# A change to a kernel

A Trainium2 kernel in raw Bass. Each change is traced through the code before it is run; then its result is given, and at the end why.

## The inputs

From the reference program:

~~~python
D_MODEL = 1024
BATCH = 1
SEQ = 256
DEPTH = 1
DEC_BATCH = 8
DEC_SEQ = 4
PAST_LEN = 2048
PAGE_SIZE = 128
GDN_HEADS = 8
GDN_DK = 128
GDN_DV = 128
GDN_CONV = 4
GDN_CHUNK = 64
QK_W = GDN_HEADS * GDN_DK
V_W = GDN_HEADS * GDN_DV
QKV_W = 2 * QK_W + V_W
CONF_DIM = D_MODEL
CONF_WIDTH = 31
MEM_LEN = 256
XA_HEADS = 4
XA_DH = D_MODEL // XA_HEADS
N_EXPERTS = 32
TOP_K = 4
D_FF = D_MODEL
SWIGLU_ALPHA = 1.702
SWIGLU_LIMIT = 7.0
SPLITS = (QKV_W, QKV_W + V_W, QKV_W + V_W + GDN_HEADS, QKV_W + V_W + 2 * GDN_HEADS,
          QKV_W + V_W + 2 * GDN_HEADS + 2 * CONF_DIM)
N_IN = SPLITS[-1] + 2 * D_MODEL
kernel_name = "hybrid_gdn_conformer_memxattn_moe_step"
~~~

The reference program's inputs, by name, type and shape:

~~~text
x_prompt: float32 [1, 256, 1024]
x_sample: float32 [8, 4, 1024]
mem_prompt: float32 [1, 256, 1024]
state_gdn: float32 [1, 8, 8, 128, 128]
state_gdn_conv: float32 [1, 8, 3, 3072]
state_conf_conv: float32 [1, 8, 30, 1024]
cache_mem_k: float32 [1, 8, 256, 4, 256]
cache_mem_v: float32 [1, 8, 256, 4, 256]
norm_mix: float32 [1, 1024]
w_in: float32 [1, 1024, 8208]
gdn_conv_w: float32 [1, 4, 3072]
gdn_a_log: float32 [1, 8]
gdn_dt_bias: float32 [1, 8]
gdn_norm: float32 [1, 128]
gdn_o: float32 [1, 1024, 1024]
conf_conv_w: float32 [1, 31, 1024]
conf_conv_b: float32 [1, 1024]
conf_ln_g: float32 [1, 1024]
conf_ln_b: float32 [1, 1024]
conf_pw2: float32 [1, 1024, 1024]
conf_pw2_b: float32 [1, 1024]
w_out: float32 [1, 1024, 1024]
norm_xa: float32 [1, 1024]
norm_mem: float32 [1, 1024]
xa_q: float32 [1, 1024, 1024]
xa_kv: float32 [1, 1024, 2048]
xa_o: float32 [1, 1024, 1024]
norm_ffn: float32 [1, 1024]
router_w: float32 [1, 1024, 32]
router_b: float32 [1, 32]
moe_w1: float32 [1, 32, 1024, 2048]
moe_b1: float32 [1, 32, 2048]
moe_w2: float32 [1, 32, 1024, 1024]
moe_b2: float32 [1, 32, 1024]
norm_final: float32 [1024]
~~~

## The kernel

This version passes the check below. Parts that the changes do not touch are left out, as marked.

~~~python
from contextlib import ExitStack
import concourse.bass as bass
from concourse import mybir
F32 = mybir.dt.float32
I32 = mybir.dt.int32
BF16 = mybir.dt.bfloat16
ALU = mybir.AluOpType
ACT = mybir.ActivationFunctionType
AX = mybir.AxisListType.X
P = 128
D = 1024
KC = D // P
SEQ, NB, DT = 256, 8, 4
NS = NB * DT
T = SEQ + NS
TT = (T + P - 1) // P
TROWS = [P, P, NS]
# ... lines 18 to 27 left out
E, TOPK = 32, 4
FC = D // P
CAP = 64
LEVELS = 7
RING = 12
PCOL = 256
EPI = 12
def build(nc, d):
    with ExitStack() as ctx:
        def sb(name, shape, dt=F32):
            return ctx.enter_context(nc.sbuf_tensor(name, shape, dt))
        def sem(name):
            return ctx.enter_context(nc.semaphore(name))
        bank = [ctx.enter_context(nc.psum_tensor(f"bank{i}", [P, 512], F32)) for i in range(8)]
        ident = sb("ident", [P, P])
        ones = sb("ones", [P, P])
# ... lines 44 to 56 left out
        ring = sb("ring", [P, RING, 2048])
        xT = sb("xT", [P, KC, T])
        hT = sb("hT", [P, KC, T])
        arena = sb("arena", [P, 19200])
        SC = sb("SC", [P, 3, T])
# ... lines 62 to 69 left out
        def at(off, *shape):
            n = 1
            for s in shape:
                n *= s
            v = arena[:, off:off + n]
            if len(shape) == 2:
                return v.rearrange("p (a b) -> p a b", a=shape[0])
            if len(shape) == 3:
                return v.rearrange("p (a b c) -> p a b c", a=shape[0], b=shape[1])
            return v
# ... lines 80 to 95 left out
        def vec(name, k):
            return prm[:, VEC[name] + k:VEC[name] + k + 1]
# ... lines 98 to 145 left out
        def dense(n):
            return ring[:, SLOT[n], :].rearrange("p (k n) -> p k n", k=KC)
        def wide(n):
            return ring[:, SLOT[n], :].rearrange("p (k n) -> p k n", k=2)
        w_here = [sem(f"w_here{i}") for i in range(RING)]
        w_free = sem("w_free")
        AHEAD = 2
        ahead_here = [sem(f"ahead_here{i}") for i in range(AHEAD)]
        ld_par, ld_conf, ld_gdn, ld_small = [sem(f"ld_{n}") for n in ("par", "conf", "gdn", "small")]
        ld_x0, ld_x1, ld_x2, ld_gain = [sem(f"ld_{n}") for n in ("x0", "x1", "x2", "gain")]
        rows_squared, diag_made, inv_spread, mix_made, mean_clear = [
            sem(n) for n in ["rows_squared", "diag_made", "inv_spread", "mix_made", "mean_clear"]]
        ld_mem, ld_state, masks_made, pads_made, tr_done, proj_done = [
            sem(n) for n in ["ld_mem", "ld_state", "masks_made", "pads_made", "tr_done", "proj_done"]]
        sq_made, sq_used, root_in, root_made, norm_made, act_self = [
            sem(n) for n in ["sq_made", "sq_used", "root_in", "root_made", "norm_made", "act_self"]]
        dve_self, pool_self, sig_made, acc_made, ab_done, ab_dve = [
            sem(n) for n in ["dve_self", "pool_self", "sig_made", "acc_made", "ab_done", "ab_dve"]]
        ab_act, g_pe, g_dve, g_act, g_pool, st_out = [
            sem(n) for n in ["ab_act", "g_pe", "g_dve", "g_act", "g_pool", "st_out"]]
        fill_done, ld_ab, sqm_made, sqv_made = [sem(n) for n in ["fill_done", "ld_ab", "sqm_made", "sqv_made"]]
        fill_free = [sem(f"fill_free{i}") for i in range(2)]
        kk_made = sem("kk_made")
        stores, conf_tail_made, taps_made, conf_made, conv_made = [
            sem(n) for n in ["stores", "conf_tail_made", "taps_made", "conf_made", "conv_made"]]
        centred, scaled, silu_made, st_conf_rows = [
            sem(n) for n in ["centred", "scaled", "silu_made", "st_conf_rows"]]
        st_gdn_rows, l2_read, gl_made, banks_clear, gc_done = [
            sem(n) for n in ["st_gdn_rows", "l2_read", "gl_made", "banks_clear", "gc_done"]]
        gc_read, o_made, scores_done, max_made, exp_made = [
            sem(n) for n in ["gc_read", "o_made", "scores_done", "max_made", "exp_made"]]
        probs_made, pt_done, pt_made, xo_done, xo_made, s_scores = [
            sem(n) for n in ["probs_made", "pt_done", "pt_made", "xo_done", "xo_made", "s_scores"]]
        v_used, chosen_made, counts_done, rounds_made = [
            sem(n) for n in ["v_used", "chosen_made", "counts_done", "rounds_made"]]
        p_made, xg_done, xg_evac, gate_made, sigm_made, act_made = [
            sem(n) for n in ["p_made", "xg_done", "xg_evac", "gate_made", "sigm_made", "act_made"]]
        scat_done, scat_add, ex_self, ex_pe, ex_dve, ex_actv = [
            sem(n) for n in ["scat_done", "scat_add", "ex_self", "ex_pe", "ex_dve", "ex_actv"]]
        b1_made, which_made, hi_made, gates_made, gates_T_done, gates_T_made, b2_done = [
            sem(n) for n in ["b1_made", "which_made", "hi_made", "gates_made", "gates_T_done", "gates_T_made", "b2_done"]]
# ... lines 187 to 194 stand in the diff
        tail_clear, pad_clear, xq_pad_made, xo_rows_made, xo_turned = [
            sem(n) for n in ["tail_clear", "pad_clear", "xq_pad_made", "xo_rows_made", "xo_turned"]]
        l2_done, l2_inv = [sem(n) for n in ["l2_done", "l2_inv"]]
        gained, mean_in, mean_root, inv_made, tok_turned, lo_made, y_turned, y_dve, y_act = [
            sem(n) for n in ["gained", "mean_in", "mean_root", "inv_made", "tok_turned", "lo_made", "y_turned", "y_dve", "y_act"]]
        tr_free = [sem(f"tr_free{i}") for i in range(2)]
        proj_free = [sem(f"proj_free{i}") for i in range(4)]
        def chain(eng, s):
# ... lines 203 to 211 left out
        for t in range(TT):
            for half in range(2):
                r = TROWS[t]
                in_jobs.append((f"x{t}", [(st_x[0:r, t, P * (4 * half + i):P * (4 * half + i + 1)], r) for i in range(4)],
                                xT[:, 4 * half:4 * half + 4, P * t:P * t + r], (4, r)))
# ... lines 217 to 230 left out
        row_sq, mean_sq = ring[:, 8, 0:D], SC[:, 2, 0:TT]
        inv_diag = SC[:, 0:2, :].rearrange("p a b -> p (a b)")[:, 0:TT * P].rearrange("p (t n) -> p t n", t=TT)
        conf_tail = at(A_SA + QC * P + QC * 27, KC, CM + NS)
        gdn_tail = at(A_SA + QC * P, QC, GM + NB * GM)
        conf_rows = at(A_Z, D)
# ... lines 236 to 299 left out
        tap_rows = [ring[:, 7, NS * CW * i:NS * CW * (i + 1)].rearrange("p (n j) -> p n j", j=CW) for i in range(2)]
        conf_sum = [SC[:, i, 0:SEQ] for i in range(2)]
        var_sq = [ring[:, 7, T * i:T * (i + 1)] for i in range(7)] + [SC[:, 0, :]]
# ... lines 303 to 313 left out
        mem_rows = ring[:, 5, :].rearrange("p (a b) -> p a b", a=2)
        mem_sq = [ring[:, 5, ML * i:ML * (i + 1)] for i in range(KC)]
        memT = ring[:, 6, :].rearrange("p (a b) -> p a b", a=KC)
        mem_k, mem_v = mem_rows, ring[:, 7, :].rearrange("p (a b) -> p a b", a=2)
# ... lines 318 to 326 left out
        tok_hi, tok_lo = half(0, TT, D), half(1536, TT, D)
# ... lines 328 to 332 left out
        inv_norm = at(3772, 3)
# ... lines 334 to 338 left out
        ident_b, slot_pair = half(3940, P), at(4004, 2 * CAP)
        gates_hl = half(4132, TT * E, 2)
        hot_in, hot_out = half(4228, TT, CAP), half(4324, TT, 2 * CAP)
        gate_sel, gate_parts, gate_slot = half(4516, TT, 2), at(4520, 2), at(4522, 1)
        xg = at(4608, KC, CAP)
        gate_, lin_, sig_, act_ = [at(5120 + 512 * i, 512) for i in range(4)]
        act_T = at(7168, 4, P)
        y_hi, y_lo = half(7680, 512), half(7936, 512)
        hot_T = [half(8192 + 144 * i, T) for i in range(2)]
        pick_b1, which = half(8480, CAP), at(8512, E)
        sc_flat, mask_flat = SC.rearrange("p a b -> p (a b)"), level_mask.rearrange("p a b -> p (a b)")
        ex_xg = sc_flat[:, 0:KC * CAP].rearrange("p (a b) -> p a b", a=KC)
        ex_cg = sc_flat[:, KC * CAP:KC * CAP + T]
        ex_y = sg.rearrange("p a b -> p (a b)")[:, 0:512]
        ex_pg = mask_flat[:, 0:TT * 2 * CAP].rearrange("p (a b) -> p a b", a=TT)
        ex_onehot = mask_flat[:, 384:576].bitcast(BF16).rearrange("p (a b) -> p a b", a=TT)
        b2_rows = at(17920, D)[0:E]
        gates_T = wide_rows.rearrange("p a b -> p (a b)")[0:E, 0:T]
        ahead = at(8704, 2 * AHEAD, 2048)
        b1_f, b1_rows = at(14848, 2 * D)[0:3 * E], half(16896, 2 * D)
# ... lines 359 to 364 stand in the diff
                eng.wait_ge(conv_made, n + 1)
            elif n < SIG_Z:
                eng.wait_ge(conf_tail_made, n - SIG_GLU + 1)
            elif n < SIG_LN:
                fill_left(eng, ("z", n - SIG_Z))
            else:
                eng.wait_ge(silu_made, n - SIG_LN + 1)
        XPE = {"gather": 1, "hidden": 2, "turned": 3, "gates": 4, "output": 5, "scatter": 6}
        XDVE = {"onehot": 2, "pg": 3, "xg": 5, "gate": 6, "act": 9, "act_T": 10, "cg": 11, "y": 12, "add": 13}
# ... lines 374 to 376 left out
        def ahead_of(e, i):
            return isinstance(e, int) and e == 1 and i < 2 * AHEAD
        def at_least(eng, s, v):
            if not isinstance(v, int) or v > 0:
                eng.wait_ge(s, v)
        def place_of(e, i):
            return PAIRS[i if isinstance(e, int) and e == 0 else (i - AHEAD) % len(PAIRS)]
        def w_slot(e, i):
            return place_of(e, i // 2)[i % 2]
        def w_count(e, i):
            before = BASE[place_of(e, i // 2)[0]]
            if i // 2 < AHEAD and not (isinstance(e, int) and e == 0):
# ... lines 389 to 392 left out
        def load_rounds(eng, e):
            return eng.value_load(rounds[0:1, 0, bass.ds(e, 1)], min_val=0, max_val=(T - 1) // CAP)
        def rounds_so_far(eng, e):
            return eng.value_load(rounds[0:1, 1, bass.ds(e, 1)], min_val=0, max_val=E * (T - 1) // CAP)
# ... lines 397 to 405 left out
        def level_cols(l):
            return slice(0, P * (TT if l == 1 else 2))
        def step(eng, s, steps, h, name):
            eng.wait_ge(s, len(steps) * h + steps.index(name) + 1)
        tile_cols = [slice(0, P), slice(P, 2 * P), slice(2 * P, T)]
# ... lines 411 to 426 left out
        def _(pe):
# ... lines 428 to 440 left out
            sq = [0]
            def sum_squares(b, n=KC, cols_=T, lag=0):
                for k in range(n):
                    pe.wait_ge(sq_made, sq[0] + 1)
                    mm(bank[b][:, 0:cols_], ones[:, :], SC[:, sq[0] % 2, 0:cols_],
                       start=(k == 0), stop=(k == n - 1)).then_inc(sq_used, 1)
# ... lines 447 to 454 left out
            def project_half(job, n, half, rhs, gained_from=None):
                if job >= 4:
                    job_left(pe, job - 4)
                for k in range(KC):
                    if gained_from is not None:
                        pe.wait_ge(gained, gained_from + k + 1)
# ... lines 461 to 463 left out
            def sum_square(k):
                pe.wait_ge(sq_made, sq[0] + 1)
                mm(bank[6][:, 0:T], ones[:, :], SC[:, sq[0] % 2, 0:T],
                   start=(k == 0), stop=(k == KC - 1)).then_inc(sq_used, 1)
# ... lines 468 to 476 left out
            def token_sum(k, start):
                pe.wait_ge(sq_made, sq[0] + 1)
                for t in range(TT):
                    last = mm(bank[6][0:TROWS[t], E * TT + t:E * TT + t + 1], SC[:, sq[0] % 2, tile_cols[t]], ones[:, 0:1],
                              start=start and t == 0, stop=(k == KC - 1), skip_group_check=True)
                last.then_inc(sq_used, 1)
                sq[0] += 1
# ... lines 484 to 612 left out
            def l2_sum(n, rows, b):
                pe.wait_ge(sq_made, sq[0] + 1)
                i = n % H
                mm(bank[b][rows, 0:T], pick[:, 2 * H - 1 - i:2 * H - 1 - i + H], SC[:, sq[0] % 2, :],
                   start=(i == 0), stop=(i == H - 1)).then_inc(sq_used, 1)
                sq[0] += 1
            def l2_spread(n, sel, rows, b, read):
                if read is not None:
                    pe.wait_ge(l2_read, read)
                mm(bank[b][:, 0:T], sel[rows], SC[rows, 2, :], start=True, stop=True).then_inc(l2_done, 1)
# ... lines 623 to 872 left out
            def router_chunk(k):
                pe.wait_ge(gained, KC + k + 1)
# ... lines 875 to 905 left out
            def turn_gates():
                pe.wait_ge(gates_made, 1)
                for t in range(TT):
                    last = tp(bank[3][0:E, P * t:P * t + TROWS[t]], gates_[0:TROWS[t], t, :], ident[0:TROWS[t], 0:TROWS[t]])
                last.then_inc(gates_T_done, 1)
            def output_bias(c):
                if c == 0:
                    pe.wait_ge(gates_T_made, 1)
                    pe.wait_ge(ld_b2, 16)
                if c >= 4:
                    pe.wait_ge(b2_added, c - 3)
                mm(bank[SCATTER[c % 4]][:, 0:T], b2_rows[:, P * c:P * (c + 1)], gates_T, start=True, stop=True).then_inc(b2_done, 1)
            def gather(hot, signal, first=False):
                for n, part in enumerate((tok_hi, tok_lo)):
                    if first:
                        pe.wait_ge(lo_made if n else hi_made, 2 * TT)
                    for k in range(KC):
                        for t in range(TT):
                            last = mm(bank[0][:, CAP * k:CAP * (k + 1)], part[:, t, 2 * P * (k // 2) + k % 2:2 * P * (k // 2 + 1):2],
                                      hot[:, t, 0:CAP],
                                      start=(n == 0 and k == 0 and t == 0), stop=(n == 1 and k == KC - 1 and t == TT - 1),
                                      skip_group_check=True)
                last.then_inc(signal, 1)
            def half_of(b, n):
                return bank[b][CAP * n:CAP * (n + 1), :]
            def hidden_bias():
                for q in range(4):
                    last = mm(half_of(1 + q // 2, q % 2), pick_b1, b1_rows[:, 512 * q:512 * (q + 1)],
                              start=True, stop=False, skip_group_check=True)
                return last
            def hidden(e, k, x, quarters=range(4)):
                w_wait(e, k)
                rows = ahead[:, k, :] if ahead_of(e, k) else ring[:, w_slot(e, k), :]
                for q in quarters:
                    last = mm(half_of(1 + q // 2, q % 2), x[:, k, :], rows[:, 512 * q:512 * (q + 1)],
                              start=False, stop=(k == KC - 1), skip_group_check=True)
# ... lines 942 to 946 left out
            def output(e, i, b):
                w_wait(e, KC + i)
                for f in range(2 * i, 2 * i + 2):
                    for n in range(2):
                        o = 1024 * (f % 2) + 512 * n
                        last = mm(half_of(b, n), act_T[:, f % 4, CAP * (f // 4):CAP * (f // 4 + 1)],
                                  ring[:, w_slot(e, KC + i), o:o + 512], start=(f == 0), stop=(f == FC - 1),
                                  skip_group_check=True)
                return last
            def turn_hot(e):
                pe.wait_ge(hot_made, e + 1)
                at_least(pe, scat_add, e * 8)
                for t in range(TT):
                    n = TROWS[t]
                    mm(bank[7][:, P * t:P * t + n], hot_out[:, t, :], ident_b[:, 0:n], start=True, stop=True)
                for t in range(TT):
                    last = mm(bank[7][:, T:T + 2], hot_out[:, t, :], gate_sel[:, t, :], start=(t == 0), stop=(t == TT - 1))
                last.then_inc(turned, 1)
            def scatter(e, c):
# ... lines 966 to 971 stand in the diff
                f_ = slice(P * (c % 4), P * (c % 4 + 1))
                mm(out, y_hi[:, f_], hot_T[c // 4], start=True, stop=False)
                mm(out, y_lo[:, f_], hot_T[c // 4], start=False, stop=True).then_inc(scat_done, 1)
            def extra(e, first):
                n = load_rounds(pe, e)
                with pe.If(n > 0):
                    r0 = rounds_so_far(pe, e)
                    with pe.Fori(0, n) as j:
# ... lines 980 to 982 left out
                        if not first:
                            at_least(pe, scat_add, e * 8 - 8)
                            pe.wait_ge(hot_T_made, e)
# ... lines 986 to 994 left out
                        for t in range(TT):
                            rows = TROWS[t]
# ... lines 997 to 1003 left out
                        for c in range(KC):
                            if c >= 2:
                                pe.wait_ge(ex_dve, r * XD + XDVE["add"] + c - 2)
                            h_ = slice(CAP * (c // 4), CAP * (c // 4 + 1))
                            mm(bank[4 + c % 2][:, 0:T], ex_y[h_, P * (c % 4):P * (c % 4 + 1)], ex_cg[h_, :],
                               start=True, stop=True).then_inc(ex_pe, 1)
                        pe.wait_ge(ex_dve, r * XD + XD)
            def expert(e, first, last_one):
# ... lines 1012 to 1014 left out
                for k in range(K_SPLIT):
                    hidden(e, k, xg).then_inc(w_free, 1)
                    if not first and k in (1, 4):
                        for c in range(4):
                            scatter(e - 1, 4 * (k // 4) + c)
# ... lines 1020 to 1026 left out
                last.then_inc(glu_done, 1)
                for k in range(K_SPLIT, KC):
                    hidden(e, k, xg, (2, 3)).then_inc(w_free, 1)
                if not last_one:
# ... lines 1031 to 1034 left out
                if first:
                    pe.wait_ge(b2_added, KC)
                turn_hot(e)
                pe.wait_ge(act_T_made, e + 1)
                for i in range(4):
                    output(e, i, 6).then_inc(w_free, 1)
            pe.wait_ge(p_made, 1)
            gather(hot_in, xg_done, True)
            pe.wait_ge(b1_made, 1)
            pe.wait_ge(rounds_made, 1)
            for e in (0, 1):
                extra(e, e == 0)
                expert(e, e == 0, False)
            with pe.Fori(2, E - 1) as e:
                extra(e, False)
# ... lines 1050 to 1066 stand in the diff
        def _(sp):
            sp.dma_start(st_x[:, 0, :], d["x_prompt"][0, 0:P]).then_inc(ld_x0, 16)
            sp.dma_start(st_x[:, 1, :], d["x_prompt"][0, P:SEQ]).then_inc(ld_x1, 16)
            def parameters():
                for name, c in VEC.items():
                    if name != "norm_mix":
                        v = d[name] if name == "norm_final" else d[name][0]
                        r = 1 if name == "gdn_norm" else KC
                        sp.dma_start(st_par[c:c + r, 0, :], v.rearrange("(r n) -> r n", n=P)).then_inc(ld_par, 16)
# ... lines 1076 to 1078 left out
            for n, src in enumerate(pieces):
# ... lines 1080 to 1082 left out
                elif SLOT[n] in GDN_SLOTS:
# ... lines 1084 to 1089 left out
                dst = ring[:, SLOT[n], :]
# ... lines 1091 to 1093 left out
            def expert_in(e, ready):
                for i in range(len(PAIRS)):
# ... lines 1096 to 1100 left out
                    else:
                        dst, here = ring[:, a:a + 2, :], w_here[a]
# ... lines 1103 to 1111 left out
            def second_ready(i):
                if i == 0:
                    sp.wait_ge(proj_done, J_XO + KC)
                elif i < AHEAD:
                    sp.wait_ge(b1_made, 1)
                else:
                    sp.wait_ge(w_free, 2 * (i - AHEAD) + 2)
            def third_ready(i):
                sp.wait_ge(w_free, EPI - 2 * AHEAD + 2 * i + 2 if i < AHEAD else EPI + 2 * i + 2)
# ... lines 1121 to 1123 left out
            with sp.Fori(3, E) as e:
                expert_in(e, lambda i: sp.wait_ge(w_free, e * EPI - EPI + (2 * i + 2)))
# ... lines 1126 to 1132 left out
        def _(pool):
# ... lines 1134 to 1211 left out
            own(pool.memset(hot_T[0], 0.0))
            own(pool.memset(hot_T[1], 0.0))
            own(pool.memset(which, 0.0))
            for j in range(4):
                own(pool.affine_select(out=which, in_=which, compare_op=ALU.not_equal, fill=1.0, base=-E * j,
                                       pattern=[[-1, E]], channel_multiplier=1), which_made if j == 3 else pool_self)
            pool.wait_ge(ld_b1, 48)
            own(pool.tensor_copy(b1_rows[0:3 * E, :], b1_f))
            for j in (2, 1):
# ... lines 1221 to 1226 stand in the diff
            V = nc.vector
            tt, ts, stt, cp = V.tensor_tensor, V.tensor_scalar, V.scalar_tensor_tensor, V.tensor_copy
            sq, root, norm = [0], [0], [0]
            def root_of(b, scale, eps, cols_=T):
                root[0] += 1
                ts(SC[:, 2, 0:cols_], b[:, 0:cols_], scale, eps, ALU.mult, ALU.add).then_inc(root_in, 1)
                dve.wait_ge(root_made, root[0])
                return V.reciprocal(SC[:, 2, 0:cols_], SC[:, 2, 0:cols_])
            def normed(src, gain, dst, cols_=T):
                norm[0] += 1
                for k in range(KC):
                    ins = stt(dst(k), src(k), vec(gain, k), SC[:, 2, 0:cols_], ALU.mult, ALU.mult)
                    if k == KC - 1:
                        own(ins, norm_made, norm[0])
            def rms(gain, b=6):
                sq[0] += KC
                dve.wait_ge(sq_used, sq[0])
                own(root_of(bank[b], 1.0 / D, 1e-6))
                normed(lambda k: xT[:, k, :], gain, lambda k: hT[:, k, :])
# ... lines 1246 to 1248 left out
            def read_in(n0, n1):
                for n in range(n0, n1):
                    kind, srcs, dst, shape = in_jobs[n]
                    read_bank(n, dst, shape, P, sum(r for _, r in srcs))
            own(V.memset(SC[:, 2, 0:TT + 1], 1.0), mean_clear)
            read_in(0, N_FIRST)
            dve.wait_ge(rows_squared, TT)
            own(ts(mean_sq, mean_sq, 1.0 / D, 1e-6, ALU.mult, ALU.add), root_in)
# ... lines 1257 to 1259 left out
            for t in range(TT):
                own(ts(inv_diag[:, t, :], ident[:, :], mean_sq[:, t:t + 1], None, ALU.mult), diag_made if t == TT - 1 else dve_self,
# ... lines 1262 to 1264 left out
            for k in range(KC):
                ins = stt(hT[:, k, :], xT[:, k, :], vec("norm_mix", k), bank[7][:, 0:T], ALU.mult, ALU.mult)
# ... lines 1267 to 1274 left out
            def l2_begin(rows, b, scale, eps, sel, factor):
                sq[0] += H
                root[0] += 1
                own(ts(sel[rows], ident[rows, rows].unsqueeze(2).to_broadcast((H, H, P)), factor, None, ALU.mult))
                dve.wait_ge(sq_used, sq[0])
                ts(SC[rows, 2, :], bank[b][rows, 0:T], scale, eps, ALU.mult, ALU.add).then_inc(root_in, 1)
            def l2_end(rows):
                dve.wait_ge(root_made, root[0])
                own(V.reciprocal(SC[rows, 2, :], SC[rows, 2, :]), l2_inv)
# ... lines 1284 to 1286 left out
            for c in range(QC):
# ... lines 1288 to 1296 left out
                for i in range(1, GC):
# ... lines 1298 to 1300 left out
                    else:
                        own(stt(acs, gdn_hist[:, c, :, i:i + DT], gdn_w(i, c), acs, ALU.mult, ALU.add), acc_made, wait=False)
# ... lines 1303 to 1362 left out
            def side_work():
# ... lines 1364 to 1390 left out
                for k in range(KC):
                    own(tt(cvx[:, k, 0:T], cvx[:, k, 0:T], SC[:, 2, :], ALU.subtract), centred, wait=False)
# ... lines 1393 to 1464 left out
            for h in range(H):
# ... lines 1466 to 1472 left out
                own(V.tensor_reduce(k_last, k_last_p, AX, ALU.add), g_dve, wait=False)
                fill()
                for l in range(1, LEVELS):
                    fill(4)
                    if l == 6:
                        P_("wide_out")
                        dve.wait_ge(decayed_states, h + 1)
                        for i in range(2):
                            s_ = states[:, 4 * i:4 * i + 4, :].rearrange("p b n -> p (b n)")
                            own(tt(s_, s_, bank[4 + i][:, :], ALU.add), g_dve if i else dve_self)
                    s_ = level_cols(l)
                    P_(f"z{l}")
                    if l < LEVELS - 1:
                        own(tt(fl("x")[:, s_], fl("x")[:, s_], bank[X_BANK][:, s_], ALU.subtract), g_dve, wait=False)
                    own(tt(fl("xt")[:, s_], fl("xt")[:, s_], bank[Z_BANK][:, s_], ALU.subtract), g_dve, wait=False)
# ... lines 1488 to 1492 left out
                    if l == 4:
                        A_("ws")
                        own(tt(s4(vnT_s), s4(bank[5][:, 0:NS]), w_q_s[:, :, 0, :], ALU.add), g_dve)
# ... lines 1496 to 1516 left out
                own(tt(s4(qkv[:, 2 * H + h, SEQ:T]), s4(bank[4][:, SEQ:T]), w_q_s[:, :, 1, :], ALU.add))
                if h:
                    dve.wait_ge(st_prompt, 16 * h)
                own(stt(s_fin, s_one, G["eg"][:, 1, P - 1:P], bank[5][:, 3 * P:4 * P], ALU.mult, ALU.add), g_dve)
# ... lines 1521 to 1526 left out
            for n in range(H):
                m = 2 * H + n
                dve.wait_ge(l2_done, m + 1)
                own(stt(qkv[:, m, 0:T], qkv[:, m, 0:T], vec("gdn_norm", 0), bank[4 + n % 2][:, 0:T], ALU.mult, ALU.mult),
                    l2_read)
                own(tt(qkv[:, m, 0:T], qkv[:, m, 0:T], zs[:, n, :], ALU.mult), o_made, wait=False)
            for c in range(KC):
                j = J_O + c
                job_ready(dve, j)
                own(tt(gate_a[:, c, :], proj_bank(j), gate_a[:, c, :], ALU.mult))
                own(tt(gate_a[:, c, :], gate_a[:, c, :], gate_b[:, c, :], ALU.add), proj_free[j % 4], j // 4 + 1)
            def residual(j0, gain):
                for c in range(KC):
                    j = j0 + c
# ... lines 1541 to 1549 stand in the diff
            sq[0] += KC
            dve.wait_ge(sq_used, sq[0])
            own(root_of(bank[6], 1.0 / D, 1e-6))
            for c in range(KC):
                j = J_XQ + c
                job_ready(dve, j)
                own(tt(xq[:, c, :], proj_bank(j), SC[:, 2, :], ALU.mult), proj_free[j % 4], j // 4 + 1)
            sc = XC ** -0.5 * P ** -0.5
            def row_max(u, b):
                own(V.tensor_reduce(stat[:, 32 + u:33 + u], bank[b][:, 0:ML], AX, ALU.max))
                own(ts(stat[:, u:u + 1], stat[:, 32 + u:33 + u], -sc, None, ALU.mult), max_made)
            def divide(u, p_):
                dve.wait_ge(exp_made, u + 1)
                own(V.reciprocal(stat[:, 16 + u:17 + u], stat[:, 16 + u:17 + u]))
                own(ts(probs[:, p_, :], probs[:, p_, :], stat[:, 16 + u:17 + u], None, ALU.mult), probs_made)
# ... lines 1565 to 1596 left out
            own(V.memset(tok_hi[:, TT - 1, :], 0.0), wait=False)
            own(V.memset(tok_lo[:, TT - 1, :], 0.0), tail_clear, wait=False)
            for zero in (logits, gates_, top, place, tie_pad, run_a, run_b, row_a, row_b):
                own(V.memset(zero, 0.0), wait=False)
            own(V.memset(inv_norm, 1.0), wait=False)
            own(V.memset(ex_off, float(CAP)), wait=False)
            own(cp(ident_b, ident[:, :]), wait=False)
            own(cp(slot_pair.rearrange("p (i n) -> p i n", i=2), slot_id[:, :].unsqueeze(1).to_broadcast((P, 2, CAP))))
# ... lines 1605 to 1611 stand in the diff
                f_ = slice(512 * hf, 512 * hf + 512)
                dve.wait_ge(hi_made, g + 1)
                own(stt(tok_lo[0:r, t, f_], bank[TOK_BANK[g]][0:r, :], inv_norm[0:r, t:t + 1], tok_hi[0:r, t, f_],
                        ALU.mult, ALU.subtract), lo_made, wait=False)
            for t in range(TT):
                r = TROWS[t]
                own(stt(logits[0:r, t, :], bank[6][0:r, E * t:E * (t + 1)], inv_norm[0:r, t:t + 1], rbias[0:r, :],
                        ALU.mult, ALU.add), wait=(t == TT - 1))
            for t in range(TT):
                r = TROWS[t]
# ... lines 1622 to 1626 left out
            def running(a, b, c):
                for n in range(RPAD.bit_length()):
                    s = 1 << n
                    own(tt(b[:, :, RPAD:], a[:, :, RPAD:], a[:, :, RPAD - s:RPAD + E - s], ALU.add))
                    a, b, c = b, c, b
                return a[:, :, RPAD:]
            own(V.tensor_reduce(need, chosen, AX, ALU.add), wait=False)
            run = running(tie_pad, run_a, run_b)
            own(ts(need, need, -1.0, float(TOPK), ALU.mult, ALU.add))
            own(tt(run, run, need.unsqueeze(2).to_broadcast((P, TT, E)), ALU.is_le))
            own(tt(run, run, ties, ALU.mult))
            own(tt(chosen, chosen, run, ALU.add), chosen_made)
# ... lines 1639 to 1647 left out
            own(one_hot(hot_in, slot_id, 0, CAP), p_made)
# ... lines 1649 to 1652 left out
            own(ts(extra_n, cnt, float(CAP), None, ALU.is_gt))
            for j in range(2, (T - 1) // CAP + 1):
                own(stt(extra_n, cnt, float(CAP * j), extra_n, ALU.is_gt, ALU.add))
# ... lines 1656 to 1658 left out
            own(tt(rounds[:, 1, :], r_[:, 0, :], rounds_f[:, 0, :], ALU.subtract), rounds_made)
            own(tt(gates_, logits, first_, ALU.subtract), max_made, wait=False)
            dve.wait_ge(which_made, 1)
            own(cp(pick_b1, which[:, 0:1].to_broadcast((P, CAP))), pick_made, wait=False)
            dve.wait_ge(xg_done, 1)
            own(cp(flat3(xg), bank[0][:, 0:KC * CAP]), xg_evac, wait=False)
            dve.wait_ge(exp_made, NU + 2)
            own(tt(gates_, gates_, chosen, ALU.mult))
            own(V.tensor_reduce(need, gates_, AX, ALU.add))
# ... lines 1668 to 1678 left out
            def extra(e, first):
                n = load_rounds(dve, e)
                with dve.If(n > 0):
                    r0 = rounds_so_far(dve, e)
                    c0 = [0]
                    with dve.Fori(0, n) as j:
                        r = dve.snap(r0 + j)
                        def link(ins, *_):
                            c0[0] += 1
                            ins.then_inc(ex_dve, 1)
                            dve.wait_ge(ex_dve, r * XD + c0[0])
# ... lines 1690 to 1709 left out
                        for c in range(KC):
                            dve.wait_ge(ex_pe, r * XP + XPE["scatter"] + c)
                            link(tt(xT[:, c, :], xT[:, c, :], bank[4 + c % 2][:, 0:T], ALU.add))
                        assert c0[0] == XD
            def y_low(e):
                dve.wait_ge(yhi_evac, e)
                stt(y_lo, bank[6][:, :], gate_slot, y_hi, ALU.mult, ALU.subtract).then_inc(ylo_made, 1)
            def add_in(e, c):
                dve.wait_ge(scat_done, e * 8 - 8 + (c + 1))
                tt(xT[:, c, :], xT[:, c, :], bank[SCATTER[c % 4]][:, 0:T], ALU.add).then_inc(scat_add, 1)
            def expert(e, first, last_one, at_):
# ... lines 1721 to 1729 left out
                if not first:
                    y_low(e)
                    dve.wait_ge(turned, e)
                if first:
# ... lines 1734 to 1737 left out
                    own(tt(gates_hl[:, :, 1], g_flat, gates_hl[:, :, 0], ALU.subtract))
                one_hot(hot_out, slot_pair, e, 2 * CAP)
# ... lines 1740 to 1744 left out
                if first:
                    for c in range(KC):
                        dve.wait_ge(b2_done, c + 1)
                        own(tt(xT[:, c, :], xT[:, c, :], bank[SCATTER[c % 4]][:, 0:T], ALU.add), b2_added, wait=False)
                if not last_one:
                    dve.wait_ge(xg_done, e + 1)
                    one_hot(hot_in, slot_id, e + 1, CAP).then_inc(p_made, 1)
                    dve.wait_ge(w_free, e * EPI + 1)
                    choose_bias(e + 1).then_inc(pick_made, 1)
                dve.wait_ge(glu_done, e + 1)
                def swi_link(ins, s=None):
                    link(ins, s, None if s is None else e + 1)
                swiglu(swi_link, gate_made, lambda: dve.wait_ge(sigm_made, e + 1),
                       lambda: dve.wait_ge(w_free, e * EPI + KC), act_made)
                if not last_one:
                    dve.wait_ge(xg_done, e + 2)
                    cp(flat3(xg), bank[0][:, 0:KC * CAP]).then_inc(xg_evac, 1)
                dve.wait_ge(hot_T_made, e + 1)
                link(tt(gate_slot, gate_parts[:, 0:1], gate_parts[:, 1:2], ALU.add), gate_slot_made, e + 1)
                assert n[0] == N_E, n[0]
            N_E = 2
            for e in (0, 1):
                extra(e, e == 0)
                expert(e, e == 0, False, e * N_E)
            with dve.Fori(2, E - 1) as e:
                extra(e, False)
# ... lines 1771 to 1784 stand in the diff
                own(ts(y_rows[0:r, t, 0:512], bank[t][0:r, :], inv_norm[0:r, t:t + 1], None, ALU.mult), y_dve, wait=False)
        @block.scalar
        def _(act):
            own = chain(act, act_self)
            A = nc.scalar.activation
            sq, root = [0], [0]
            def squares(src, n=KC, cols_=T):
                for k in range(n):
                    if sq[0] >= 2:
                        act.wait_ge(sq_used, sq[0] - 1)
                    A(SC[:, sq[0] % 2, 0:cols_], src(k), ACT.Square).then_inc(sq_made, 1)
                    sq[0] += 1
            def take_root(cols_=T):
                root[0] += 1
                act.wait_ge(root_in, root[0])
                A(SC[:, 2, 0:cols_], SC[:, 2, 0:cols_], ACT.Sqrt).then_inc(root_made, 1)
# ... lines 1801 to 1804 left out
            def read_bank(n, dst, shape, rows=P, w=512):
                act.wait_ge(tr_done, n + 1)
                A(dst, view(4 + n % 2, rows, w, shape), ACT.Copy).then_inc(tr_free[n % 2], 1)
# ... lines 1808 to 1812 left out
            A(SC[:, 2, TT:TT + 1], SC[:, 2, TT:TT + 1], ACT.Sqrt)
            for t, here in ((0, ld_x0), (1, ld_x1), (2, ld_x2)):
                r = TROWS[t]
                act.wait_ge(here, 16)
                own(A(row_sq[0:r, :], st_x[0:r, t, :], ACT.Square, accum_out=mean_sq[0:r, t:t + 1]), rows_squared)
# ... lines 1818 to 1837 left out
            def q_raw(c):
# ... lines 1839 to 1847 left out
                A(gdn_tail[:, c, GM:GM + NB * GM].rearrange("p (b s) -> p b s", s=GM),
                  s4(proj_bank(j)[:, SEQ:T])[:, :, DT - GM:DT], ACT.Copy).then_inc(proj_free[j % 4], 1)
# ... lines 1850 to 1854 left out
            def l2_take_root(rows):
                root[0] += 1
                act.wait_ge(root_in, root[0])
                A(SC[rows, 2, :], SC[rows, 2, :], ACT.Sqrt).then_inc(root_made, 1)
# ... lines 1859 to 1880 left out
            def side_work():
# ... lines 1882 to 1901 left out
                for k in range(KC):
                    A(mem_sq[k], memT[:, k, :], ACT.Square).then_inc(sqm_made, 1)
# ... lines 1904 to 1942 left out
                for k in range(KC):
                    act.wait_ge(centred, k + 1)
                    A(var_sq[k], cvx[:, k, 0:T], ACT.Square).then_inc(sqv_made, 1)
# ... lines 1946 to 1952 left out
                for k in range(KC):
                    act.wait_ge(scaled, k + 1)
                    sigmoid(SIG_LN + k, cvx[:, k, 0:T], bias=vec("conf_ln_b", k)).then_inc(sig_made, 1)
# ... lines 1956 to 1958 left out
                for i in range(4):
# ... lines 1960 to 1962 left out
                    A(mem_kT[:, 4 * (i % 2):4 * (i % 2) + 4, P * (i // 2):P * (i // 2 + 1)],
                      fill_bank(key)[:, :].rearrange("p (a b) -> p a b", a=4), ACT.Copy).then_inc(freed(key)[0], 1)
            side = side_work()
            due, mark = [next(side)], [0]
            def sample_taps():
                for c in range(KC):
# ... lines 1969 to 1971 left out
                    for j in range(CW):
# ... lines 1973 to 1978 left out
                        else:
                            A(out, x, ACT.Copy, scale=conf_w(j, c)).then_inc(taps_made, 1)
# ... lines 1981 to 2000 left out
            def key_scores(h):
                act.wait_ge(scores_rows, h + 1)
                A(G["mt"].rearrange("p a b -> p (a b)"), bank[2][:, 0:w3], ACT.Copy).then_inc(kk_made, 1)
# ... lines 2004 to 2013 left out
            for h in range(H):
# ... lines 2015 to 2020 left out
                A(flat("x"), bank[1][:, 0:w3], ACT.Copy).then_inc(g_act, 1)
                fill()
                for l in range(1, LEVELS):
                    P_(f"y{l}")
                    A(flat("y")[:, level_cols(l)], bank[Y_BANK][:, level_cols(l)], ACT.Copy).then_inc(g_act, 1)
# ... lines 2026 to 2032 left out
                    if l == 2:
                        P_("w_s")
                        A(flat("nwt")[:, SEQ:T], bank[5][:, 3 * P:3 * P + NS], ACT.Copy, scale=-1.0).then_inc(g_act, 1)
                    if l == 4:
                        P_("sample")
                        A(w_q_s.rearrange("p b i s -> p (b i s)"), bank[4][:, 0:64], ACT.Copy).then_inc(g_act, 1)
                    fill()
                P_("w")
                A(flat("nwt")[:, P:2 * P], bank[4][:, 3 * P:4 * P], ACT.Copy, scale=-1.0).then_inc(g_act, 1)
                fill()
                P_("s1")
                A(s_one, bank[5][:, P:2 * P], ACT.Copy).then_inc(g_act, 1)
# ... lines 2045 to 2059 left out
            def token_root(n):
                act.wait_ge(mean_in, n)
                A(inv_norm, inv_norm, ACT.Sqrt).then_inc(mean_root, 1)
# ... lines 2063 to 2068 left out
            for u in range(2 * XH + 1):
                if u < 2 * XH:
# ... lines 2071 to 2073 left out
                    own(A(probs[:, u % 2, :], bank[u % 2][:, 0:ML], ACT.Exp, bias=stat[:, u:u + 1], scale=sc,
# ... lines 2075 to 2081 left out
                if u:
# ... lines 2083 to 2085 left out
                    A(xo[:, XC * h:XC * h + XC, P * t:P * (t + 1)],
                      bank[v % 2][:, ML:2 * ML].rearrange("p (c n) -> p c n", c=XC), ACT.Copy).then_inc(xo_made, 1)
            u = 2 * XH
            act.wait_ge(max_made, u + 1)
            own(A(probs[:, 0, :], bank[6][:, 0:ML], ACT.Exp, bias=stat[:, u:u + 1], scale=sc,
                  accum_out=stat[:, 16 + u:17 + u]), exp_made)
            act.dma_start(b2_rows, d["moe_b2"][0]).then_inc(ld_b2, 16)
            act.wait_ge(v_used, NB)
            A(xo_rows, bank[6][:, 0:ML], ACT.Copy).then_inc(xo_rows_made, 1)
            act.wait_ge(xo_turned, 1)
            A(xo[:, :, SEQ:T].rearrange("p (h c) n -> p h c n", c=XC),
              bank[7][:, 0:ML].rearrange("p (c h n) -> p h c n", c=XC, h=XH), ACT.Copy).then_inc(xo_made, 1)
# ... lines 2098 to 2103 left out
            for g in range(2 * TT):
                t, hf = g % TT, g // TT
                r = TROWS[t]
                act.wait_ge(tok_turned, g + 1)
                own(A(tok_hi[0:r, t, 512 * hf:512 * hf + 512], bank[TOK_BANK[g]][0:r, :], ACT.Copy, scale=inv_norm[0:r, t:t + 1]),
# ... lines 2109 to 2111 left out
            def extra(e, first):
                n = load_rounds(act, e)
                with act.If(n > 0):
                    r0 = rounds_so_far(act, e)
                    with act.Fori(0, n) as j:
                        r = act.snap(r0 + j)
                        act.wait_ge(ex_dve, r * XD + XDVE["gate"])
                        A(sig_, gate_, ACT.Sigmoid, scale=1.702).then_inc(ex_actv, 1)
            def results(e):
                act.wait_ge(w_free, e * EPI)
                act.wait_ge(gate_slot_made, e)
                A(y_hi, bank[6][:, :], ACT.Copy, scale=gate_slot).then_inc(yhi_evac, 1)
            def expert(e, first, last_one):
                if not first:
                    results(e)
                act.wait_ge(gate_made, e + 1)
                A(sig_, gate_, ACT.Sigmoid, scale=1.702).then_inc(sigm_made, 1)
                act.wait_ge(act_turned, e + 1)
                A(act_T.rearrange("p a b -> p (a b)"), bank[3][:, :], ACT.Copy).then_inc(act_T_made, 1)
                act.wait_ge(turned, e + 1)
                A(gate_parts, bank[7][:, T:T + 2], ACT.Copy)
                for n in range(2):
                    h_ = slice(CAP * n, CAP * (n + 1))
                    last = A(hot_T[n][h_, :], bank[7][h_, 0:T], ACT.Copy)
                last.then_inc(hot_T_made, 1)
            act.wait_ge(rounds_made, 1)
            act.wait_ge(which_made, 1)
            for e in (0, 1):
                extra(e, e == 0)
                expert(e, e == 0, False)
            with act.Fori(2, E - 1) as e:
                extra(e, False)
# ... lines 2144 to 2154 stand in the diff
                r = TROWS[t]
                act.wait_ge(y_turned, TT + t + 1)
                A(y_rows[0:r, t, 512:D], bank[3 + t][0:r, :], ACT.Copy, scale=inv_norm[0:r, t:t + 1]).then_inc(y_act, 1)
                if t == 1:
                    act.wait_ge(y_dve, 2)
                    act.wait_ge(y_act, 2)
                    act.dma_start(d["out_y_p"][0, P:SEQ], y_rows[:, 1, :]).then_inc(stores, 16)
            act.wait_ge(stores, 16 * 6)
# ... lines 2163 to 2166 left out
INS = ["x_prompt", "x_sample", "mem_prompt", "state_gdn", "state_gdn_conv", "state_conf_conv", "cache_mem_k",
# ... lines 2168 to 2170 left out
       "moe_b2", "norm_final"]
OUTS = [("y_p", (1, SEQ, D)), ("y_s", (NB, DT, D)), ("state_p", (1, 1, H, P, P)), ("gconv_p", (1, 1, GM, QC * P)),
        ("conf_p", (1, 1, CM, D)), ("mem_k", (1, 1, ML, XH, XC * P)), ("mem_v", (1, 1, ML, XH, XC * P)),
        ("state_s", (1, NB, H, P, P)), ("gconv_s", (1, NB, GM, QC * P)), ("conf_s", (1, NB, CM, D))]
def kernel(**inputs):
# ... lines 2176 to 2187 left out
    return tuple(r.results[0][f"out_{name}"] for name, _ in OUTS)
~~~

## The check

Each version is built for the chip and then run in the instruction-level simulator with its race detector on. The run must end, and the outputs must be finite and agree with the reference within bounds. A version can fail by a data race, a semaphore race, a deadlock, NaN or inf, wrong values, a read of memory that it has not written, or a refusal by the build. The simulator fills memory that was never written with NaN and refuses most reads of bytes that still belong to an earlier tile.

## Change 1, to the kernel above

~~~diff
--- before.py
+++ after.py
@@ -187,8 +187,8 @@
         hot_made, turned, hot_T_made, gate_slot_made, pick_made, act_turned, act_T_made, ld_b1 = [
             sem(n) for n in ["hot_made", "turned", "hot_T_made", "gate_slot_made", "pick_made", "act_turned",
                              "act_T_made", "ld_b1"]]
-        b2_added, ld_b2, yhi_evac, ylo_made, glu_done = [
-            sem(n) for n in ["b2_added", "ld_b2", "yhi_evac", "ylo_made", "glu_done"]]
+        b2_added, ld_b2, yhi_evac, ylo_made, glu_done, sums_copied, low_gained = [
+            sem(n) for n in ["b2_added", "ld_b2", "yhi_evac", "ylo_made", "glu_done", "sums_copied", "low_gained"]]
         scores_rows, decay_in, decay_exp, xt_start = [sem(n) for n in ["scores_rows", "decay_in", "decay_exp", "xt_start"]]
         rows_done, kv_turned, spread_made, decayed_states, st_prompt = [
             sem(n) for n in ["rows_done", "kv_turned", "spread_made", "decayed_states", "st_prompt"]]
@@ -359,6 +359,8 @@
         SCATTER = (3, 4, 5, 7)
         TOK_BANK = (4, 5, 0, 1, 2, 3)
         y_rows = at(0, TT, D)
+        end_sq = ring[:, 6:8, :].rearrange("p a b -> p (a b)")[:, 0:KC * T].rearrange("p (k n) -> p k n", k=KC)
+        END_SUM = T + 8
         SIG_GLU, SIG_Z, SIG_LN = QC, QC + KC, QC + 2 * KC
         def sg_left(eng, n):
             if n < SIG_GLU:
@@ -966,6 +968,8 @@
                 if c == 0:
                     pe.wait_ge(hot_T_made, e + 1)
                     pe.wait_ge(ylo_made, e + 1)
+                elif c < 4 and isinstance(e, int) and e == E - 1:
+                    pe.wait_ge(ylo_made, E + c)
                 if c >= 4:
                     pe.wait_ge(scat_add, e * 8 + (c - 3))
                 out = bank[SCATTER[c % 4]][:, 0:T]
@@ -1050,17 +1054,26 @@
                 expert(e, False, False)
             extra(E - 1, False)
             expert(E - 1, False, True)
-            for c in range(4):
+            for c in range(KC):
                 scatter(E - 1, c)
-            for c in range(4):
-                scatter(E - 1, c + 4)
-                token_sum(c, c == 0)
-            pe.wait_ge(gained, 2 * KC + 4)
+            def column_sum(k):
+                pe.wait_ge(sq_made, sq[0] + 1)
+                mm(bank[6][NS * (k % 4):NS * (k % 4 + 1), 0:T], ones[:, 0:NS], end_sq[:, k, :], start=(k < 4), stop=(k >= 4),
+                   skip_group_check=True).then_inc(sq_used, 1)
+                sq[0] += 1
+            for k in range(4):
+                column_sum(k)
+            pe.wait_ge(low_gained, 4)
             for t in range(TT):
                 turn_rows(t, t, 0, y_turned)
-            for c in range(4, KC):
-                token_sum(c, False)
-            pe.wait_ge(gained, 3 * KC)
+            for k in range(4, KC):
+                column_sum(k)
+            pe.wait_ge(sums_copied, 1)
+            for t in range(TT):
+                last = mm(bank[6][0:TROWS[t], END_SUM + t:END_SUM + t + 1], SC[:, 2, tile_cols[t]], ones[:, 0:1],
+                          start=True, stop=True)
+            last.then_inc(sq_used, 1)
+            pe.wait_ge(gained, 2 * KC + 4)
             for t in range(TT):
                 turn_rows(3 + t, t, 1, y_turned)
         @block.sync
@@ -1221,6 +1234,9 @@
                 rows = slice(0, E * j)
                 own(pool.tensor_tensor(b1_f[rows, :], b1_f[rows, :], b1_rows[rows, :], ALU.subtract))
                 own(pool.tensor_copy(b1_rows[rows, :], b1_f[rows, :]), b1_made if j == 1 else pool_self)
+            for c in range(4):
+                pool.wait_ge(scat_add, 8 * E - KC + c + 1)
+                own(pool.tensor_scalar(hT[:, c, :], xT[:, c, :], vec("norm_final", c), None, ALU.mult), low_gained)
         @block.vector
         def _(dve):
             own = chain(dve, dve_self)
@@ -1541,9 +1557,9 @@
                     job_ready(dve, j)
                     own(tt(xT[:, c, :], xT[:, c, :], proj_bank(j), ALU.add), proj_free[j % 4], j // 4 + 1)
                     own(ts(hT[:, c, :], xT[:, c, :], vec(gain, c), None, ALU.mult), gained, wait=False)
-            def token_norms(n):
-                own(ts(inv_norm[:, 0:2], bank[6][:, E * TT:E * TT + 2], 1.0 / D, 1e-6, ALU.mult, ALU.add))
-                own(ts(inv_norm[0:NS, 2:3], bank[6][0:NS, E * TT + 2:E * TT + 3], 1.0 / D, 1e-6, ALU.mult, ALU.add), mean_in)
+            def token_norms(n, c0, scale):
+                own(ts(inv_norm[:, 0:2], bank[6][:, c0:c0 + 2], scale, 1e-6, ALU.mult, ALU.add))
+                own(ts(inv_norm[0:NS, 2:3], bank[6][0:NS, c0 + 2:c0 + 3], scale, 1e-6, ALU.mult, ALU.add), mean_in)
                 dve.wait_ge(mean_root, n)
                 own(V.reciprocal(inv_norm, inv_norm), inv_made)
             residual(J_OUT, "norm_xa")
@@ -1605,7 +1621,7 @@
             residual(J_XO, "norm_ffn")
             sq[0] += KC
             dve.wait_ge(sq_used, sq[0])
-            token_norms(1)
+            token_norms(1, E * TT, 1.0 / D)
             def token_low(g):
                 t, hf = g % TT, g // TT
                 r = TROWS[t]
@@ -1771,14 +1787,18 @@
                 expert(e, False, False, e * N_E)
             extra(E - 1, False)
             expert(E - 1, False, True, (E - 1) * N_E)
-            y_low(E)
+            for q in range(4):
+                dve.wait_ge(yhi_evac, E + q)
+                f_ = slice(P * q, P * (q + 1))
+                stt(y_lo[:, f_], bank[6][:, f_], gate_slot, y_hi[:, f_], ALU.mult, ALU.subtract).then_inc(ylo_made, 1)
             for c in range(KC):
                 add_in(E, c)
+            for c in range(4, KC):
                 dve.wait_ge(scat_add, 8 * E - KC + c + 1)
                 own(ts(hT[:, c, :], xT[:, c, :], vec("norm_final", c), None, ALU.mult), gained, wait=False)
-            sq[0] += KC
+            sq[0] += KC + 1
             dve.wait_ge(sq_used, sq[0])
-            token_norms(2)
+            token_norms(2, END_SUM, 1.0 / (NS * D))
             for t in range(TT):
                 r = TROWS[t]
                 dve.wait_ge(y_turned, t + 1)
@@ -2144,11 +2164,18 @@
                 expert(e, False, False)
             extra(E - 1, False)
             expert(E - 1, False, True)
-            results(E)
+            act.wait_ge(w_free, E * EPI)
+            act.wait_ge(gate_slot_made, E)
+            for q in range(4):
+                f_ = slice(P * q, P * (q + 1))
+                A(y_hi[:, f_], bank[6][:, f_], ACT.Copy, scale=gate_slot).then_inc(yhi_evac, 1)
             table(ACT.Sqrt)
             for k in range(KC):
                 act.wait_ge(scat_add, 8 * E - KC + k + 1)
-                squares(lambda _: xT[:, k, :], 1)
+                A(end_sq[:, k, :], xT[:, k, :], ACT.Square).then_inc(sq_made, 1)
+                sq[0] += 1
+            act.wait_ge(sq_used, sq[0])
+            A(SC[:, 2, :], bank[6][:, 0:T], ACT.Copy).then_inc(sums_copied, 1)
             token_root(2)
             act.wait_ge(inv_made, 2)
             for t in range(TT):
~~~

### Trace

1. Hunks in order.
- Two semaphores are added, `sums_copied` and `low_gained`.
- `end_sq` is a view over ring slots 6 and 7, 8*288 = 2304 of 4096 words; `END_SUM` = 296.
- `scatter` for e = 31 gains waits on `ylo_made` for c = 1..3.
- The PE tail runs eight scatters, then `column_sum` into bank 6, transposes into banks 0..2, a three-matmul total at bank 6 columns 296..298, and transposes into banks 3..5.
- Pool gains four `tensor_scalar` writes of hT chunks 0..3.
- `token_norms` takes a column and a scale.
- The DVE tail splits y_lo into four slices, adds all eight chunks, then scales only chunks 4..7.
- The ACT tail splits y_hi into four slices, writes squares to `end_sq`, and copies bank 6 to `SC[:, 2, :]`.

2. Are the sliced handshakes counted right? Before the tail, `results(e)` ran for e = 1..31, so `yhi_evac` = 31. ACT raises it to 32, 33, 34, 35. DVE waits `E + q` = 32..35, one per slice. `ylo_made` likewise stands at 31 and rises to 32..35. `scatter(31, 0)` waits `e + 1` = 32, and c = 1, 2, 3 wait 33, 34, 35. Chunk c reads columns `P * (c % 4)`, exactly slice c; c = 4..7 follow the wait for 35. The call inside `expert(E - 1)` is `scatter(e - 1, ...)` with e - 1 = 30, so it does not enter the new branch. Each slice arrives before its reader.

3. Can the first y_hi slice overwrite data still being read by scatter(30)? ACT waits `w_free >= 384`, whose last increment comes from `output(31, 3, 6)`. That follows the scatter(30) calls on PE, and matmuls complete in program order. DVE inherits that order through `yhi_evac`. `gate_slot` is covered by `gate_slot_made >= 32` on ACT, and DVE itself made it with a link.

4. Do the two readers of bank 6 collide? After `yhi_evac` = 32, DVE reads bank 6 columns 0:128 while ACT may read 128:256. Nothing orders these reads. The Trainium skill's PSUM page says reads by ScalarE and VectorE on one bank and quadrant at the same time raise a collision on silicon, even at disjoint columns. Before the change, the full ACT read preceded the full DVE read. In the check, though, both are reads, they touch different bytes, and neither writes the bank. Whether its detector counts read against read as a bank conflict is not shown. The attention loop keeps scores in columns 0:ML and outputs in ML:2ML of one bank, with DVE and ACT as readers, but its ordering lines are left out. This stays an open risk.

5. Could PE write bank 6 during those reads? `column_sum(0)` follows scatter(31, 3) in PE order, which waited `ylo_made >= 35`. All four DVE reads and, through `yhi_evac`, all four ACT reads are done. No write meets a read.

6. Column sums: k = 0..3 go to partitions 0, 32, 64, 96 with `ones[:, 0:NS]`, M = 32 and N = 288. Each has `start=True` on its own quadrant; the skill's PSUM page makes the cleared region the bank times written quadrants, so the four groups do not clear each other. k = 4..7 land on the same quadrants with start false, and add. The transposes between them go to banks 0..2. Start partition 96 is an allowed column tile. Bank 6 then holds, in each row of quadrant q, the sum of chunks q and q + 4. All 128 rows are written.

7. The total: lhsT = `SC[:, 2, tile_cols[t]]`, rhs = a column of ones, so each token gets 32 times its sum of squares. The scale `1.0 / (NS * D)` removes the 32. Columns 296, 297 and 298 lie outside 0:288 and within 512. Each total is a single matmul with start, so clearing bits loses no open sum. DVE reads rows 0:128 of the first two and 0:32 of the third, which are the rows written.

8. Do the counts end? PE's eight column sums raise `sq_used` by 8 and the totals raise it once more. ACT adds 8 to its count and waits for that; DVE adds `KC + 1` and waits for the ninth. ACT copies bank 6 after the eighth, increments `sums_copied`, and PE waits for it before the totals. DVE needs nothing from ACT before its `gained` work. No circle: PE's `low_gained >= 4` depends on Pool, which waits for `scat_add` 249..252. DVE makes those from scatters already issued. Scatter 4 needs `scat_add` 249, and DVE adds chunk 0 before waiting for scatter 4's result.

9. Is `end_sq` free? ACT passed `w_free >= 384`, so every weight read is finished. The last sync expert is E - 1, whose weights PE had awaited. Chunk k is squared after `scat_add` 248 + k + 1. PE waits one `sq_made` increment per chunk, and ACT finishes them in order.

10. Is `SC[:, 2, :]` free? `ex_cg` occupies flat words 512..799 and overlaps 576..863. Its last PE read in extra(31) precedes the column sums, which ACT awaits. DVE's uses precede its last `scat_add` increments, also awaited. `table` is left out but its place is unchanged.

11. Pool: the operands are SBUF xT, hT and a [P, 1] fp32 scalar from prm, so no PSUM access. Pool and DVE write different hT chunks. Older hT readers lie far behind `scat_add` 249. `own` on Pool already accepted `b1_made` as its second argument. PE reads chunks 0..3 after all four increments. A Pool instruction completes only when all eight cores are done, so core drift matters to nobody waiting on the semaphore.

12. `gained`: two residuals give 16, the tail four more, 20 = `2 * KC + 4`. PE waits exactly that before the second transposes. Banks 3, 4 and 5 were last read by `add_in` c = 4, 5, 6, which precede those increments. Banks 0..2 were last read by DVE in earlier expert work, behind the scatter waits.

13. Weighing: counts, values and storage agree on every traced path. The riskiest storage reuse is `end_sq`, closed by `act.wait_ge(w_free, E * EPI)`. The remaining risk is the overlap of ACT and DVE reads in bank 6, a real hazard on silicon but a read beside a read of different bytes in the simulator. If that detector counts it, the failure would be a bank conflict. The forecast is a pass with that reservation.

Verdict before the run: it passes the check (chance of passing: 64 in 100).

### Result

The version failed with a data race.

~~~text
PsumBankConflict: PSUM bank conflict (core 0): DVE READ(bank6) and the earlier Activation READ(bank6) both use PSUM bank 6, partitions 0-31, and nothing orders them: the earlier instruction is Activation instruction #956 and engine DVE is only synchronized with Activation instructions through #953.
Prior Instruction I-9997 : ACT Activation out=[dt.bfloat16@arena_set+15744:[[38400, 128], [1, 128]]] in=[dt.float32@bank6_set+384:[[512, 128], [1, 128]], 0, dt.float32@arena_set+4522:[[19200, 128], [1, 1]], 0] func=ActivationFunctionType.Copy  update:S[yhi_evac]++1
Current Instruction I-8482 : DVE TensorScalarPtr wait:S[yhi_evac]>=32 out=[dt.bfloat16@arena_set+15872:[[38400, 128], [1, 128]]] in=[dt.float32@bank6_set:[[512, 128], [1, 128]], dt.float32@arena_set+4522:[[19200, 128], [1, 1]], dt.bfloat16@arena_set+15360:[[38400, 128], [1, 128]]] op0=AluOpType.mult reverse0=False op1=AluOpType.subtract reverse1=False apply_transpose=False is_tensor_scalar_addr=False is_scalar_tensor_tensor=True is_tensor_tensor_scan=False negate_second_output=False  update:S[ylo_made]++1
~~~

## Trying a fix

Step 4 found this fault. Activation #956 is slice q = 3 (`bank6_set+384`), and the DVE instruction is slice q = 0, waiting `yhi_evac` >= 32, which covers only #953. `E + q` is too low for a bank-wide order, so all four Activation reads must come first, at `E + 3` = 35.

~~~diff
--- before.py
+++ after.py
@@ -1789,5 +1789,5 @@
             expert(E - 1, False, True, (E - 1) * N_E)
             for q in range(4):
-                dve.wait_ge(yhi_evac, E + q)
+                dve.wait_ge(yhi_evac, E + 3)
                 f_ = slice(P * q, P * (q + 1))
                 stt(y_lo[:, f_], bank[6][:, f_], gate_slot, y_hi[:, f_], ALU.mult, ALU.subtract).then_inc(ylo_made, 1)
~~~

`yhi_evac` stands at 31 before the tail and ACT raises it to 35 without waiting for DVE's tail, so the wait ends and all four ACT reads precede the first DVE read. The slices of `y_lo` still release the scatters one by one. The later bank 6 accesses are ordered by `ylo_made`, `sq_used` and `sums_copied`. The new wait adds no circle; what remains is a fault in the Pool or column-sum code that the first one hid. Chance of passing: 82 in 100.

The patched version passed the check.

The pass confirms that one wait ends the bank 6 conflict, and that the column sums, the Pool scaling and the new counts hold in the check; the patched version was not run on a chip. The patch cures the fault. It gives up the overlap of the ACT and DVE slices. The four `yhi_evac` steps now release nothing singly, so one ACT read would serve. The `y_lo` slices still release the scatters.

## Why change 1 failed

The rule comes from the message and from the PSUM page of the Trainium skill: ScalarE and VectorE may not use one bank and quadrant at the same time, reads against reads and disjoint columns included. Before the change `results(E)` made one whole read, and `y_low(E)` waited for it. On a chip, the page measured a `PSUM_COLLISION` error and wrong data for such overlapping reads.

The trace in hindsight. Step 4 found the hazard between DVE's slice 0 and a later ACT slice, wrote "Nothing orders these reads", and cited the page's read-against-read rule. It then left the matter open because "they touch different bytes, and neither writes the bank". Step 13 repeated that as "a read beside a read of different bytes in the simulator" and forecast a pass. The assumption that the detector works by bytes or needs a write was never supported: the page sets the unit as bank by quadrant, and nothing in the check's description exempts such a pair. `dve.wait_ge(yhi_evac, E + q)` at q = 0, against ACT's q = 1 to 3, settled it before the run, and the patched version changes that one line. Step 8's "DVE needs nothing from ACT before its `gained` work" is also false: DVE waits for `yhi_evac`, which ACT raises, before any of it. No circle follows, since ACT raises `yhi_evac` without waiting for DVE's tail. Recounted, the semaphore values of steps 2, 3, 8 and 12 hold.

To carry over. When two of TensorE, ScalarE and VectorE use one PSUM bank and a handshake per slice releases the second engine, check that no later access of the first can overlap the second's accesses to the same bank and quadrant. Two reads of different columns also conflict.
